# A change to a kernel

A Trainium2 kernel in raw Bass. Each change is traced through the code before it is run; then its result is given, and at the end why.

## The inputs

From the reference program:

~~~python
D_MODEL = 1024
BATCH = 1
SEQ = 256
DEPTH = 2
D_MIX = D_MODEL
HG_HEADS = 4
HG_DK = 128
HG_DV = 128
HG_W = HG_HEADS * HG_DV
HG_CHUNK = 64
NSA_HEADS = 8
NSA_KV_HEADS = 2
NSA_DH = 64
NSA_G = NSA_HEADS // NSA_KV_HEADS
NSA_W = NSA_HEADS * NSA_DH
KV_W = NSA_KV_HEADS * NSA_DH
CMP_BLOCK = 32
CMP_STRIDE = 16
CMP_HIDDEN = 128
SLC_BLOCK = 64
SLC_TOPK = 16
SLC_Q_BLOCK = 64
WINDOW = 512
Q_BLOCK = 128
FORCE_SCORE = 1e4
ROPE_THETA = 500000.0
ROPE_DIM = NSA_DH // 4
PLE_DIM = 256
RMS_EPS = 1e-6
IN_SPLITS = (HG_W,) * 5 + (NSA_W,) + (KV_W,) * 6 + (3 * NSA_HEADS, NSA_W)
IN_COLS = 5 * HG_W + NSA_W + 6 * KV_W + 3 * NSA_HEADS + NSA_W
N_EVEN = (DEPTH + 1) // 2
N_ODD = DEPTH // 2
LRU_WIDTH = D_MODEL // 2
LRU_HEADS = 8
LRU_HEAD_DIM = LRU_WIDTH // LRU_HEADS
LRU_CONV = 4
LRU_C = 8.0
LRU_MIN_RAD = 0.9
LRU_MAX_RAD = 0.999
SC_WIDTH = D_MODEL // 2
SC_CONV = 3
EVEN_IN = 2 * LRU_WIDTH + 3 * SC_WIDTH
SGU_WIDTH = D_MODEL // 2
SGU_HEADS = 8
CHUNK = 128
FOX_HEADS = 8
def setup_inputs(seed=0):
    out = dict(first_inputs(seed))
    for name, value in second_inputs(seed + 1).items():
        if name != "x":
            out[name + "_2"] = value
    return out
def setup_inputs(seed=0):
    import zlib
    import numpy as np
    out = dict(_drawn_inputs(seed))
    spreads = {}
    factors = {'hgrn_onorm_g': 4.602,
     'nsa_qnorm_g': 8.0,
     'nsa_knorm_g': 8.0,
     'cmp_pe': 4.902,
     'ple_norm_g': 5.378,
     'lru_ba_2': 8.0,
     'lru_bx_2': 5.257,
     'sgu_norm_2': 5.59,
     'fox_bf_2': 4.945,
     'sgu_b_2': 2.892}
    for name, (base, spread) in spreads.items():
        noise = np.random.default_rng([zlib.crc32(name.encode()), seed]).standard_normal(out[name].shape)
        drawn = base * np.exp(spread * noise) if base else spread * noise
        out[name] = __import__('jax').numpy.asarray(drawn.astype(out[name].dtype))
    for name, factor in factors.items():
        out[name] = (out[name] * factor).astype(out[name].dtype)
    return out
~~~

## The kernel

This version passes the check below. Parts that the changes do not touch are left out, as marked.

~~~python
from contextlib import ExitStack
import numpy as np
import concourse.bass as bass
from concourse import mybir
P = 128
T = 256
NT = T // P
D = 1024
ND = D // P
DEPTH = 2
HALF = 512
NH4 = HALF // P
# ... lines 13 to 21 left out
SLOTS = 3
PANEL = 2048
# ... lines 24 to 117 left out
    def put(key, src, c0, n, split=True):
# ... lines 119 to 134 left out
LOADS, LOAD_NO, SPLIT_NO = panel_plan()
LANDED = []
# ... lines 137 to 140 left out
def build(nc, a, out):
    fills = {}
    bank_fills = [0] * 8
    with ExitStack() as ctx:
        def sb(name, cols, dt=F32):
            return ctx.enter_context(nc.sbuf_tensor(name, [P, cols], dt))
        sems = {}
        def sem(name):
            if name not in sems:
                sems[name] = ctx.enter_context(nc.semaphore(name))
            return sems[name]
        PS = ctx.enter_context(nc.psum_tensor("ps", [P, 4096], F32))
        ps = [PS[:, 512 * b:512 * (b + 1)] for b in range(8)]
        psum_full = [sem(f"psum_full{b}") for b in range(8)]
        psum_free = [sem(f"psum_free{b}") for b in range(8)]
        panel_landed = [sem(f"panel_landed{s}") for s in range(SLOTS)]
# ... lines 157 to 161 left out
        def v3(t, n, off=0):
            w = t.shape[1] - off
            return t[:, off:off + w].rearrange("p (n w) -> p n w", n=n)
        H = sb("residual", ND * T)
        XH, XL = sb("input_high", ND * T, F32R), sb("input_low", ND * T, F32R)
        SQ = sb("squares", ND * T)
        RAW = sb("panels", SLOTS * PANEL)
        HI, LO = sb("panels_high", SLOTS * PANEL, F32R), sb("panels_low", SLOTS * PANEL, F32R)
        Y = UW = XF = SQ
# ... lines 171 to 203 left out
        SC = sb("cmp_scores", 256)
        SS = sb("small", 256)
        PCT = sb("cmp_probs_t", 256)
        VCB = sb("cmp_values", 512)
        HID = sb("cmp_hidden", 64)
        HIDV = sb("cmp_hidden_rep", P)
        KC = sb("cmp_k", 64)
        KCZ = sb("cmp_k_padded", 64)
# ... lines 212 to 217 stand in the diff
        raw, high_slots, low_slots = ([t[:, s * PANEL:(s + 1) * PANEL] for s in range(SLOTS)] for t in (RAW, HI, LO))
        def const(name):
            at, n = CONST_COLS[name]
            return CN[:, at:at + n]
        def vec(name, n=0, m=1):
            at = VEC_AT[name] + n
            return VC[:, at:at + m]
        h3, xf3, sq3, xh3, xl3 = (v3(t, ND) for t in (H, XF, SQ, XH, XL))
        ident = const("ident")
# ... lines 227 to 230 left out
        ac = v3(AC, 4)
        vh = v3(VH, NT)
# ... lines 233 to 248 left out
        vrows = v3(QN, 8)
        FINAL, OUT, TS = UK[:, :], KZ, SS[:, 0:8]
        def panel_size(n):
            name, l, *r = LOADS[n][0]
            return {"vv0": NKH * VV, "vv1": NKH * VV, "ff": ND * 8}.get(name, PANEL)
# ... lines 254 to 256 left out
        def free(name):
            return psum_free[fills[name][0]]
# ... lines 259 to 261 left out
        def bank(name):
            return ps[fills[name][0]]
# ... lines 264 to 286 left out
        sq_ready, sq_folded = sem("squares_ready"), sem("squares_folded")
# ... lines 288 to 305 left out
        kc_ready = sem("cmp_k_ready")
        cmp_shift_ready, cmp_exp_ready, cp_ready = (sem("cmp_shifted_ready"), sem("cmp_exp_ready"),
                                                    sem("cmp_probs_ready"))
        nmax_ready = sem("neg_max_ready")
        exps_ready = sem("exps_ready")
        p_ready = sem("probs_ready")
        sig_ready, gate_tanh_ready = sem("gate_sigmoids_ready"), sem("gate_tanh_ready")
# ... lines 313 to 318 stand in the diff
        down_done, half_done = sem("ffn_down_done"), sem("half_by_token_done")
        out_stored = sem("out_stored")
        gain_landed, token_out = sem("final_gain_landed"), sem("out_by_token_ready")
        token_squares, token_squares_added = sem("out_squares_ready"), sem("out_squares_added")
        token_rinv = sem("out_rinv_ready")
        dve_step, act_step = sem("vector_step"), sem("scalar_step")
        BF = sb("forget_bias", 1)
        glu = [v3(t, 4) for t in (SG, HZ)]
        ones, head_ones = const("ones"), const("head_ones")
# ... lines 328 to 331 left out
        unscaled_no = {n: i for i, n in enumerate(gains)}
# ... lines 333 to 336 left out
        ul, uh = ([U[:, (s * ND + c) * T:(s * ND + c + 1) * T] for c in range(ND)] for s in range(2))
        first_up = v3(KQ, 4)
        GH, GL = sb("ffn_hidden_high", 1024, F32R), sb("ffn_hidden_low", 1024, F32R)
        hidden = [v3(VH[:, par * 512:(par + 1) * 512], 2) for par in range(2)]
        gh3, gl3 = ([v3(t[:, par * 512:(par + 1) * 512], 2) for par in range(2)] for t in (GH, GL))
        block = ctx.enter_context(nc.Block())
        @block.tensor
        def _(pe):
# ... lines 345 to 352 left out
            def done(name, ins):
                order_of[name] = len(order_of)
                ins.then_inc(psum_full[fills[name][0]], 1)
                last_done[0] = name
            next_split = [SLOTS]
# ... lines 358 to 360 left out
            def freed(key, when, place):
                panel_free[key] = when
                while next_split[0] < len(SPLIT_KEYS):
                    q = next_split[0]
                    n = LOAD_NO[SPLIT_KEYS[q]]
                    before, loaded_before = SPLIT_KEYS[q - SLOTS], LOADS[n - SLOTS][0]
# ... lines 367 to 372 left out
            def landed(key):
                n = LOAD_NO[key]
                pe.wait_ge(panel_landed[n % SLOTS], LANDED[n])
            def split(key):
                pe.wait_ge(low_ready, SPLIT_NO[key] + 1)
            def raw_panel(key, nk=ND, n=512):
                return raw[LOAD_NO[key] % SLOTS][:, 0:nk * n].rearrange("p (k n) -> p k n", k=nk)
# ... lines 380 to 395 left out
            def small_chunk(dst, w3, col, x3, nk=ND, m=P):
                for k in range(nk):
                    ins = pe.matmul(dst, w3[:, k, col:col + m], x3[:, k, :], start=(k == 0), stop=(k == nk - 1))
                return ins
# ... lines 400 to 406 left out
            def two_chunks(name, b, key, mixed=None, normed=None):
# ... lines 408 to 412 left out
                done(name, ins)
                release(key)
            def first_two(names, b, keys, nidx, sum_bank=0, sum_at=None):
                x = [(uh[k], ul[k]) if nidx in gains else (xh3[:, k, :], xl3[:, k, :]) for k in range(ND)]
                for i in range(2):
# ... lines 418 to 420 left out
                    for k in range(ND):
# ... lines 422 to 427 left out
                        for j in range(2):
                            ins = product3(ps[b[i]][:, j * T:(j + 1) * T],
                                           [t[:, k, j * P:(j + 1) * P] for t in parts(keys[i])],
                                           x[k], k == 0 and j == 0, True, skip_group_check=True)
                    if names:
                        done(names[i], ins)
# ... lines 434 to 436 left out
            def tokens(names, b, keys, cols=HALF, between=None):
                for n in range(NT):
                    begin(names[n], b + n)
                for h, key in enumerate(keys):
                    split(key)
                    for n in range(NT):
                        ins = by_token(ps[b + n][:, 0:cols], parts(key, NKH, cols), n, h)
                        if h == 1:
                            done(names[n], ins)
# ... lines 446 to 453 left out
            def norm_sum(nidx, b=0, quarters=range(4)):
                for g in quarters:
                    if g == 0:
                        begin(f"ms{nidx}", b)
                    pe.wait_ge(sq_ready, 4 * nidx + g + 1)
                    for c in (2 * g, 2 * g + 1):
                        ins = pe.matmul(ps[b][:, 0:T], ones, sq3[:, c, :], start=(c == 0), stop=(c == ND - 1))
                    if g == 3:
                        done(f"ms{nidx}", ins)
# ... lines 463 to 471 stand in the diff
            pe.wait_ge(const_landed, 16)
            pe.wait_ge(x_landed, 32)
            for g in range(4):
                begin(f"x{g}", g)
                for j in range(4):
                    c, n = 2 * g + j // 2, j % 2
                    ins = pe.transpose(ps[g][:, j * P:(j + 1) * P], xt[:, n, c * P:(c + 1) * P], ident)
                done(f"x{g}", ins)
            def scores(tag, u, q, keys, forget=None):
# ... lines 481 to 483 left out
                for n in range(NT):
                    w, c = (n + 1) * P, n * P
                    for r in range(2):
                        h = slice(64 * r, 64 * r + 64)
                        pe.matmul(ps[b[r]][:, c:c + w], q[h, n * P:(n + 1) * P], keys[h, r, 0:w],
                                  start=(n == 0), stop=True, tile_position=(64 * r, 0), skip_group_check=True)
                for r in range(2):
                    diagonal = ps[b[r]][:, 0:512].rearrange("p (n s) -> p n s", n=2)[:, :, 0:P]
                    ins = pe.matmul(diagonal, IDB[:, :], NGB[:, :].unsqueeze(1).to_broadcast([P, 2, P]),
                                    start=False, stop=True, skip_group_check=True)
                    if forget is None:
                        done(f"{tag}S{r}_{u}", ins)
                if forget is not None:
# ... lines 497 to 503 stand in the diff
                bb = pidx % 2
                pe.wait_ge(p_ready, pidx + 1)
                begin(f"{tag}A{u}", 6)
                for r in range(2):
                    pe.transpose(ps[6][:, r * T:r * T + P], probs[bb][0][:, r, :], ident)
                    ins = pe.transpose(ps[6][:, r * T + P:(r + 1) * T], probs[bb][1][:, r, 0:P], ident)
                done(f"{tag}A{u}", ins)
                begin(f"{tag}B{u}", 7)
                for r in range(2):
                    ins = pe.transpose(ps[7][:, r * P:(r + 1) * P], probs[bb][1][:, r, P:T], ident)
                done(f"{tag}B{u}", ins)
            def values(tag, u, pidx, vals, o, start, close=None):
# ... lines 516 to 518 left out
                for r in range(2):
                    pe.matmul(o[64 * r:64 * r + 64, :], vals(0, r), pt_lo[bb][:, r, :],
                              start=start, stop=True, skip_group_check=True)
                    ins = pe.matmul(o[64 * r:64 * r + 64, P:T], vals(1, r), pt_hi[bb][:, r, :],
                                    start=False, stop=True, skip_group_check=True)
                if close:
                    done(close, ins)
            def output(tag, l):
                for g in range(4):
# ... lines 528 to 530 left out
                    for ks in (range(0, 4), range(4, ND)):
                        for j in range(2):
                            for k in ks:
                                if g == 0:
                                    pe.wait_ge(y_ready, 4 * l + k // 2 + 1)
                                ins = product3(ps[b][:, j * T:(j + 1) * T],
                                               [t[:, k, j * P:(j + 1) * P] for t in parts(key)],
                                               tuple(t[:, k * T:(k + 1) * T] for t in ((GH, GL) if k < 4 else (XH, XL))),
                                               k == 0 and j == 0, True, skip_group_check=True)
                    done(f"{tag}{g}", ins)
# ... lines 541 to 545 left out
            for g in range((NVT + 3) // 4):
                begin(f"vec{g}", 4 + g)
                for j in range(min(4, NVT - 4 * g)):
                    r = min(P, NVEC - (4 * g + j) * P)
                    ins = pe.transpose(ps[4 + g][:, j * P:j * P + r], vrows[0:r, 4 * g + j, :], ident[0:r, 0:r])
                done(f"vec{g}", ins)
# ... lines 552 to 554 left out
            for l in range(DEPTH):
# ... lines 556 to 775 left out
                def output_rows(g, ks):
# ... lines 777 to 780 left out
                    for j in range(2):
                        for k in ks:
                            pe.wait_ge(y_ready, 4 * l + k // 2 + 1)
                            ins = product3(ps[b][:, j * T:(j + 1) * T], [t[:, k, j * P:(j + 1) * P] for t in parts(key)],
                                           (xh3[:, k, :], xl3[:, k, :]), k == 0 and j == 0, True,
                                           skip_group_check=True)
# ... lines 787 to 820 left out
                for g in range(4):
# ... lines 822 to 825 left out
                    for j in range(2):
                        ins = small_chunk(ps[b][:, j * T:(j + 1) * T], raw_panel(("pp", l), 2, 1024),
                                          (2 * g + j) * P, ptr[:, l], nk=2)
                    done(f"pp{g}_{l}", ins)
# ... lines 830 to 835 left out
            for l in range(DEPTH):
                L = DEPTH + l
                todo = noting(L)
                if l == 0:
                    def panels(*names):
                        for name, b in names:
                            for g in range(2):
                                two_chunks(f"{name}{g}", b + g, (f"{name}{g}", L),
                                           normed=nidx if (name, g) == ("ga", 0) else None)
                    first_two(["xa0", "xa1"], (1, 2), [("xa0", L), ("xa1", L)], nidx, 0, (0, 7))
                    panels(("ga", 5))
                    pe.wait_ge(bd_landed, 64)
                    for name, w, b in (("lr", 0, (7, 0)), ("li", 512, (1, 2))):
                        for g in range(2):
# ... lines 850 to 855 left out
                            done(f"{name}{g}", ins)
                    panels(("cp", 3), ("vb", 5), ("bp", 1))
                    normed_last[nidx] = "bp1"
                else:
                    first_two(["fq0", "fq1"], (1, 2), [("fq0", L), ("fq1", L)], nidx, 0, (1, 2))
                    for g in range(2):
# ... lines 862 to 868 stand in the diff
                    pe.wait_ge(sgu_landed, 16)
                    for g in range(2):
                        begin(f"wt{g}", (7, 2)[g])
                        for j in range(4):
                            hd = 4 * g + j
                            ins = pe.transpose(ps[(7, 2)[g]][:, j * P:(j + 1) * P],
                                               PT[:, hd * P:(hd + 1) * P], ident)
                        done(f"wt{g}", ins)
                    todo(("wt",))
                    for g in range(2):
# ... lines 879 to 890 stand in the diff
                        begin(f"sg{g}", b)
                        for j in range(2):
                            for n in range(NT):
                                for r in range(2):
                                    hd = 4 * g + 2 * j + r
                                    s = j * T + n * P
# ... lines 897 to 899 left out
                        done(f"sg{g}", ins)
# ... lines 901 to 913 left out
                    def output_rows(g, ks):
                        key, b = (f"wo{g}", L), out_banks[g]
# ... lines 916 to 918 left out
                        for j in range(2):
                            for k in ks:
                                pe.wait_ge(y_ready, 4 * L + k // 2 + 1)
                                ins = product3(ps[b][:, j * T:(j + 1) * T], [t[:, k, j * P:(j + 1) * P] for t in parts(key)],
                                               (xh3[:, k, :], xl3[:, k, :]), k == 0 and j == 0, True,
                                               skip_group_check=True)
                        if ks[-1] == ND - 1:
                            done(f"wm_{l}_{g}", ins)
                            release(key)
                    unit(0)
                    for u in range(4):
# ... lines 930 to 932 left out
                        if u == 0:
# ... lines 934 to 937 left out
                            tokens(["fv0", "fv1"], 0, [("fv0", L), ("fv1", L)])
# ... lines 939 to 978 left out
                def down_by_token(par, w, close):
                    for n in range(NT):
                        t = slice(n * P, (n + 1) * P)
                        for h in range(2):
                            for k in range(2):
                                ins = product3(ps[4 + 2 * n + h][:, :], (gh3[par][:, k, t], gl3[par][:, k, t]),
                                               [part[:, k, h * 512:(h + 1) * 512] for part in w], False, True,
                                               skip_group_check=True)
# ... lines 987 to 990 left out
                def down(par, i, close=False, first=False):
# ... lines 992 to 1002 left out
                    for g in range(4):
                        if first:
                            begin(f"down{g}_{l}", 4 + g)
                        for j in range(2):
                            c = slice((2 * g + j) * P, (2 * g + j + 1) * P)
                            for k in range(2):
                                ins = product3(ps[4 + g][:, j * T:(j + 1) * T], [w[i][:, k, c] for i in range(2)],
                                               (gh3[par][:, k, :], gl3[par][:, k, :]),
                                               first and j == 0 and k == 0, True,
                                               skip_group_check=True)
# ... lines 1013 to 1046 left out
        def _(act):
            steps = [0]
            def link(ins):
                steps[0] += 1
                ins.then_inc(act_step, 1)
                act.wait_ge(act_step, steps[0])
            def f(dst, src, func, **kw):
                return nc.scalar.activation(dst, src, func, **kw)
            def copy_out(name, dst, src):
                full(act, name)
                nc.scalar.copy(dst, src).then_inc(free(name), 1)
            def high_part(n, slot, size=PANEL, when=None, landed=None):
                if landed is None:
                    landed = LANDED[n]
                act.wait_ge(panel_landed[n % SLOTS], landed)
                if when is not None:
                    act.wait_ge(*when)
                nc.scalar.copy(high_slots[slot][:, 0:size], raw[n % SLOTS][:, 0:size]).then_inc(high_ready, 1)
# ... lines 1065 to 1078 left out
            def input_high(nidx):
                for c in range(ND):
                    act.wait_ge(xf_ready, 8 * nidx + c + 1)
                    nc.scalar.copy(xh3[:, c, :], xf3[:, c, :]).then_inc(xh_ready, 1)
# ... lines 1083 to 1095 left out
            def square(g):
                f(sq3[:, 2 * g:2 * g + 2, :], h3[:, 2 * g:2 * g + 2, :], ACT.Square).then_inc(sq_ready, 1)
            def squares(nidx, ready, between=None, quarters=range(4)):
                if 3 in quarters and (nidx == 0 or nidx not in gains):
                    log_exp()
                for g in quarters:
# ... lines 1102 to 1104 left out
                    f(sq3[:, 2 * g:2 * g + 2, :], h3[:, 2 * g:2 * g + 2, :], ACT.Square).then_inc(sq_ready, 1)
# ... lines 1106 to 1109 left out
            def norm(nidx):
                full(act, f"ms{nidx}")
                f(RINV[:, :], bank(f"ms{nidx}")[:, 0:T], ACT.Ln, bias=EPSC[:, 0:1],
                  scale=1.0 / D).then_inc(free(f"ms{nidx}"), 1)
                drained(act, f"ms{nidx}")
# ... lines 1115 to 1117 left out
            def head_rinv(names, dst, width, n):
                for j, name in enumerate(names):
                    full(act, name)
                    w = n // len(names)
                    f(dst[:, j * w:(j + 1) * w], bank(name)[:, 0:w], ACT.Ln, bias=EPSC[:, 0:1],
                      scale=1.0 / width).then_inc(free(name), 1)
                drained(act, names[-1])
                return f(dst, dst, ACT.Exp, scale=-0.5)
            def exps(tag, u, pidx):
# ... lines 1127 to 1130 left out
                for r in range(2):
# ... lines 1132 to 1136 left out
                    ins.then_inc(free(name), 1)
# ... lines 1138 to 1161 left out
            for l in range(DEPTH):
# ... lines 1163 to 1194 left out
                for place, step, *arg in agenda[l]:
# ... lines 1196 to 1205 left out
                    elif step == "copy":
                        name, dst = f"{arg[0]}_{l}", dest[arg[0]]
                        copy_out(name, dst, bank(name)[:, 0:dst.shape[1]])
                        if arg[0] == "nq1":
                            drained(act, name)
                            f(SQ[:, 0:1024], QN[:, :], ACT.Square).then_inc(qsq_ready, 1)
                    elif step == "blocks":
# ... lines 1213 to 1219 left out
                        ins.then_inc(free(name), 1)
# ... lines 1221 to 1225 left out
                    elif step == "gates":
                        for n in range(NT):
# ... lines 1228 to 1230 left out
                            f(gates[:, n, :], bank(name)[:, 2 * P:VV], ACT.Exp, scale=-1.0).then_inc(free(name), 1)
# ... lines 1232 to 1240 left out
                    elif step == "k_pad":
# ... lines 1242 to 1248 left out
                        ins.then_inc(free(name), 1)
# ... lines 1250 to 1262 left out
                    elif step == "o_square":
# ... lines 1264 to 1266 left out
                        f(SQ[:, 0:1024], QP[:, :], ACT.Square).then_inc(osq_ready, 1)
# ... lines 1268 to 1272 left out
                    elif step == "cmp_softmax":
                        act.wait_ge(cmp_shift_ready, l + 1)
                        f(SC[:, :], SC[:, :], ACT.Exp).then_inc(cmp_exp_ready, 1)
# ... lines 1276 to 1305 left out
                for g in range(4):
# ... lines 1307 to 1309 left out
                    f(Y[:, s], bank(name)[:, :], ACT.Sigmoid).then_inc(free(name), 1)
# ... lines 1311 to 1315 left out
            for l in range(DEPTH):
                if l == 0:
# ... lines 1318 to 1332 left out
                    for g in range(2):
                        full(act, f"ga{g}")
                        f(SG[:, g * 512:(g + 1) * 512], bank(f"ga{g}")[:, :],
                          ACT.Gelu_apprx_tanh).then_inc(free(f"ga{g}"), 1)
                        split_after(f"ga{g}")
                    for name, dst, bias in (("lr", HZ, "lru_ba_2"), ("li", NZ, "lru_bx_2")):
                        for g in range(2):
# ... lines 1340 to 1344 left out
                            ins.then_inc(free(f"{name}{g}"), 1)
# ... lines 1346 to 1374 left out
                else:
# ... lines 1376 to 1387 left out
                    for g in range(2):
# ... lines 1389 to 1391 left out
                        nc.scalar.copy(kz[64:128, g, 1, :, :], src[64:128]).then_inc(free(f"fk{g}"), 1)
# ... lines 1393 to 1397 left out
                    for place, step, *arg in agenda[DEPTH + l]:
# ... lines 1399 to 1402 left out
                        elif step == "zg":
                            for n in range(NT):
                                full(act, f"zg{n}")
                                f(QN[:, n * 512:(n + 1) * 512], bank(f"zg{n}")[:, :],
                                  ACT.Gelu_apprx_tanh).then_inc(free(f"zg{n}"), 1)
# ... lines 1408 to 1421 left out
                        elif step == "zu":
                            g = arg[0]
                            full(act, f"zu{g}")
                            f(SG[:, g * 512:(g + 1) * 512], bank(f"zu{g}")[:, :],
                              ACT.Gelu_apprx_tanh).then_inc(free(f"zu{g}"), 1)
# ... lines 1427 to 1514 left out
        def _(dve):
            steps = [0]
            V = nc.vector
            def step(ins):
                steps[0] += 1
                ins.then_inc(dve_step, 1)
            def settle():
                dve.wait_ge(dve_step, steps[0])
            def link(ins):
                step(ins)
                settle()
            def wide(col, shape):
                return col.to_broadcast(shape)
            def normed(nidx, gain, g0):
# ... lines 1529 to 1531 left out
                def chunk_low(c):
                    dve.wait_ge(xh_ready, 8 * nidx + c + 1)
                    V.tensor_tensor(xl3[:, c, :], xf3[:, c, :], xh3[:, c, :].bitcast(F32),
                                    ALU.subtract).then_inc(xn_ready, 1)
# ... lines 1536 to 1542 left out
            def unscaled_low(nidx, g):
                for c in (2 * g, 2 * g + 1):
                    dve.wait_ge(uh_ready, 8 * unscaled_no[nidx] + c + 1)
                    V.scalar_tensor_tensor(ul[c], h3[:, c, :], vec(gains[nidx][0], gains[nidx][1] + c),
                                           uh[c].bitcast(F32), ALU.mult, ALU.subtract).then_inc(u_ready, 1)
# ... lines 1548 to 1553 left out
            def scale_out(name, dst, factor=None):
                full(dve, name)
                scaled(dst, bank(name)[:, :], factor).then_inc(free(name), 1)
            def mixed_low(m, i):
                s = slice(i * 512, (i + 1) * 512)
                dve.wait_ge(yh_ready, 4 * m + i + 1)
                high, low = (GH, GL) if m == DEPTH and i < 2 else (XH, XL)
                V.tensor_tensor(low[:, s], Y[:, s], high[:, s].bitcast(F32), ALU.subtract).then_inc(y_ready, 1)
            def low_part(n, slot, count, size=PANEL):
                dve.wait_ge(high_ready, count)
                V.tensor_tensor(low_slots[slot][:, 0:size], raw[n % SLOTS][:, 0:size], high_slots[slot][:, 0:size].bitcast(F32),
                                ALU.subtract).then_inc(low_ready, 1)
            next_low = [0]
            def split_low(place, most=len(SPLIT_KEYS)):
                while next_low[0] < most and next_low[0] in high_from and high_from[next_low[0]] <= place:
                    q = next_low[0]
                    n = LOAD_NO[SPLIT_KEYS[q]]
                    low_part(n, q % SLOTS, q + 1, panel_size(n))
# ... lines 1572 to 1584 left out
            def normalise(tag, u, pidx, gate=None):
# ... lines 1586 to 1592 left out
                                         s4.rearrange("p (n r) -> p n r", n=NT), gate, ALU.mult))
                for n in range(NT):
                    w = (n + 1) * P
                    ins = V.tensor_tensor(probs[bb][n], probs[bb][n],
                                          s4[:, 2 * n:2 * n + 2].unsqueeze(2).to_broadcast([P, 2, w]), ALU.mult)
                ins.then_inc(p_ready, 1)
            def fold(nidx, g):
# ... lines 1600 to 1609 stand in the diff
                V.tensor_tensor(H[:, s], H[:, s], bank(name)[:, :], ALU.add).then_inc(free(name), 1)
            def add_odd_output(nidx):
                add_quarter("wm_1_0", 0)
                split_after("wm_1_0")
                unscaled_low(nidx, 0)
                add_quarter("wm_1_1", 1)
# ... lines 1616 to 1653 left out
            step(V.memset(ZR[:, :], 0.0))
            dve.wait_ge(const_landed, 16)
            V.tensor_copy(IDB[:, :], ident)
            step(V.tensor_copy(NGB[:, :], const("causal_neg")))
            for g in range(4):
                full(dve, f"x{g}")
                V.tensor_copy(H[:, g * 512:(g + 1) * 512], bank(f"x{g}")[:, :]).then_inc(free(f"x{g}"), 1)
# ... lines 1661 to 1701 left out
            for l in range(DEPTH):
# ... lines 1703 to 1718 left out
                def level(n, g):
# ... lines 1720 to 1731 left out
                    elif n == NBLK_LVL:
# ... lines 1733 to 1736 left out
                        ins.then_inc(free(name), 1)
# ... lines 1738 to 1763 left out
                for place, kind, *arg in agenda[l]:
# ... lines 1765 to 1809 left out
                    elif kind == "hidden":
# ... lines 1811 to 1813 left out
                        V.tensor_tensor(HID[:, :], bank(f"hid_{l}")[:, 0:64], SS[:, 0:64],
                                        ALU.mult).then_inc(free(f"hid_{l}"), 1)
                        drained(dve, f"hid_{l}")
                        V.tensor_copy(HIDV[:, :].rearrange("p (g r c) -> p g r c", g=2, r=4),
                                      HID[:, 32:64].rearrange("p (g c) -> p g c", g=2).unsqueeze(2)
                                      .to_broadcast([P, 2, 4, 16])).then_inc(hidden_ready, 1)
                    elif kind == "cmp_kv":
                        full(dve, f"vc_{l}")
                        V.tensor_tensor(v3(VCB, 8), const("head16").unsqueeze(2).to_broadcast([P, 8, 64]),
                                        bank(f"vc_{l}")[:, 0:64].unsqueeze(1).to_broadcast([P, 8, 64]),
                                        ALU.mult).then_inc(free(f"vc_{l}"), 1)
# ... lines 1825 to 1837 left out
                    elif kind == "cmp_softmax":
# ... lines 1839 to 1846 left out
                        V.tensor_tensor(s4, by_tile("cmp_neg"),
                                        bank(name)[:, 0:256].rearrange("p (n h c) -> p n h c", n=NT, h=8),
                                        ALU.add).then_inc(free(name), 1)
                        drained(dve, name)
                        link(V.tensor_reduce(r2, s3, AX_X, ALU.max))
                        V.tensor_tensor(s3, s3, r2.unsqueeze(2).to_broadcast([P, 16, 16]),
                                        ALU.subtract).then_inc(cmp_shift_ready, 1)
# ... lines 1854 to 1868 left out
                    elif kind == "on_half":
                        name = f"on0_{l}"
                        full(dve, name)
                        V.scalar_tensor_tensor(Y[:, 1024:1536], bank(name)[:, :], 0.5, NZ[:, 0:512],
                                               ALU.mult, ALU.mult).then_inc(free(name), 1)
# ... lines 1874 to 1890 left out
                    elif kind == "on":
                        name = f"on1_{l}"
                        full(dve, name)
                        V.scalar_tensor_tensor(Y[:, 1536:2048], bank(name)[:, :], 0.5, NZ[:, 512:1024],
                                               ALU.mult, ALU.mult).then_inc(free(name), 1)
# ... lines 1896 to 1910 left out
                for g in range(4):
# ... lines 1912 to 1915 left out
                    V.tensor_tensor(H[:, s], H[:, s], Y[:, s], ALU.add).then_inc(h_ready, 1)
# ... lines 1917 to 1925 left out
            for l in range(DEPTH):
                if l == 0:
# ... lines 1928 to 1955 left out
                    link(V.tensor_tensor(UW[:, 0:1024], QN[:, :], QN[:, :], ALU.mult))
                    V.scalar_tensor_tensor(QR[:, :], UW[:, 0:1024], 1.0, QR[:, :], ALU.add,
# ... lines 1958 to 1960 left out
                    for c in range(4):
                        s = slice(c * T, (c + 1) * T)
                        step(V.tensor_tensor_scan(UW[:, 1024 + c * T:1024 + (c + 1) * T], QN[:, s], QR[:, s], 0.0,
                                                  ALU.mult, ALU.add))
# ... lines 1965 to 1967 left out
                    settle()
                    for g in range(2):
                        s = slice(g * 512, (g + 1) * 512)
                        V.tensor_tensor(Y[:, s], UW[:, 1024 + g * 512:1024 + (g + 1) * 512], SG[:, s],
# ... lines 1972 to 1975 left out
                    for g in range(2):
                        drained(dve, f"cp{g}")
                        full(dve, f"vb{g}")
                        V.tensor_tensor(QP[:, g * 512:(g + 1) * 512], bank(f"vb{g}")[:, :],
                                        KQ[:, g * 512:(g + 1) * 512], ALU.mult).then_inc(free(f"vb{g}"), 1)
# ... lines 1981 to 1988 left out
                    settle()
                    for g in range(2):
                        full(dve, f"bp{g}")
                        V.tensor_tensor(Y[:, 1024 + g * 512:1024 + (g + 1) * 512], bank(f"bp{g}")[:, :],
                                        AD[:, g * 512:(g + 1) * 512], ALU.mult).then_inc(free(f"bp{g}"), 1)
# ... lines 1994 to 1996 left out
                        mixed_low(DEPTH, i)
                    split_after("bp1")
                else:
                    split_after("down3_0")
                    normed(nidx, "mix1_norm_2", 0)
                    for name in ("fq0", "fq1", "fk0", "fk1"):
# ... lines 2003 to 2012 stand in the diff
                    link(V.tensor_scalar(SC[0:8, :], SC[0:8, :], 0.0, None, ALU.min))
                    dve.wait_ge(act_part, 5)
# ... lines 2015 to 2024 stand in the diff
                            row_max("f", arg[0], 8 * DEPTH + arg[0])
                        elif kind == "normalise":
                            normalise("f", arg[0], 8 * DEPTH + arg[0])
                        elif kind == "zg":
                            dve.wait_ge(act_part, 6)
                            V.tensor_reduce(NT16[:, :], NZ[:, :].rearrange("p (q d) -> p q d", d=64), AX_X,
                                            ALU.add).then_inc(dve_part, 1)
                        elif kind == "zg_norm":
                            dve.wait_ge(act_part, 7)
                            V.tensor_tensor(QN[:, :].rearrange("p (q d) -> p q d", d=64),
                                            QN[:, :].rearrange("p (q d) -> p q d", d=64),
                                            NT16[:, :].unsqueeze(2).to_broadcast([P, 16, 64]),
                                            ALU.mult).then_inc(sgu_ready, 1)
                        elif kind == "wt":
                            for g in range(2):
                                full(dve, f"wt{g}")
                                V.tensor_tensor(AD[:, g * 512:(g + 1) * 512].rearrange("p (j t) -> p j t", j=4),
                                                v3(bank(f"wt{g}"), 4),
                                                const("upper").unsqueeze(1).to_broadcast([P, 4, P]),
                                                ALU.mult).then_inc(free(f"wt{g}"), 1)
                        elif kind in ("sg0", "sg1"):
# ... lines 2046 to 2049 left out
                            for j in range(2):
                                c = 2 * g + j
                                ins = V.scalar_tensor_tensor(
                                    v3(HZ, 4)[:, c, :].rearrange("p (n t) -> p n t", n=NT),
                                    bank(kind)[:, j * T:(j + 1) * T].rearrange("p (n t) -> p n t", n=NT),
                                    vec("sgu_norm_2", c), v3(AC, 4)[:, c:c + 1, :].to_broadcast([P, NT, P]),
                                    ALU.mult, ALU.add)
                            ins.then_inc(free(kind), 1)
# ... lines 2058 to 2066 left out
                        elif kind == "fo":
                            g = arg[0]
                            full(dve, f"fo{g}")
                            V.tensor_copy(Y[:, 1024 + g * 512:1024 + (g + 1) * 512],
                                          bank(f"fo{g}")[:, :]).then_inc(free(f"fo{g}"), 1)
# ... lines 2072 to 2086 left out
                def rounds(par, i, first=False, last=False):
# ... lines 2088 to 2138 left out
                    V.tensor_tensor(gl3[par], hidden[par], gh3[par].bitcast(F32), ALU.subtract).then_inc(act_ready, 1)
# ... lines 2140 to 2149 left out
            for n in range(NT):
                b = fills[f"res{n}0"][0]
                dve.wait_ge(token_squares, n + 1)
                V.tensor_tensor(TS[:, 4 + n:5 + n], TS[:, 2 * n:2 * n + 1], TS[:, 2 * n + 1:2 * n + 2],
                                ALU.add).then_inc(token_squares_added, 1)
# ... lines 2155 to 2165 left out
        def _(sp):
# ... lines 2167 to 2173 left out
            def load_panel(n):
# ... lines 2175 to 2191 left out
                for c, m in parts:
                    sp.dma_start(dst[:, :, at:at + m],
                                 w[:, c:c + m].rearrange("(k p) n -> p k n", p=P)).then_inc(panel_landed[n % SLOTS], 16)
# ... lines 2195 to 2206 left out
            sp.dma_start(BF[0:8, 0:1], a["fox_bf_2"].rearrange("a h -> h a")).then_inc(bias_landed, 16)
            def ffn(l):
                n0, q0 = LOAD_NO[("gate", l, 0)], SPLIT_NO[("gate", l, 0)]
                def round_loads(par, i):
                    for kind in range(3):
# ... lines 2212 to 2220 left out
                        sp.dma_start(dst, src).then_inc(panel_landed[n % SLOTS], 16)
# ... lines 2222 to 2227 left out
            for n, (key, *_) in enumerate(LOADS):
# ... lines 2229 to 2244 left out
                if name == "fk0":
                    sp.dma_start(FINAL, a["final_norm_2"].unsqueeze(0).to_broadcast([P, D])).then_inc(gain_landed, 16)
                    sp.dma_start(PT[:, 0:1024].rearrange("p (h s) -> p h s", h=8),
                                 a["sgu_w_2"][0].rearrange("h t s -> t h s")).then_inc(sgu_landed, 16)
                    for h in range(8):
                        r, c = h % 2, h // 2
                        sp.dma_start(AC[64 * r:64 * r + 64, c * P:(c + 1) * P],
                                     a["sgu_b_2"][0, h:h + 1, :].to_broadcast([64, P])).then_inc(bt_landed, 16)
# ... lines 2253 to 2275 left out
~~~

## The check

Each version is built for the chip and then run in the instruction-level simulator with its race detector on. The run must end, and the outputs must be finite and agree with the reference within bounds. A version can fail by a data race, a semaphore race, a deadlock, NaN or inf, wrong values, a read of memory that it has not written, or a refusal by the build. The simulator fills memory that was never written with NaN and refuses most reads of bytes that still belong to an earlier tile.

## Change 1, to the kernel above

~~~diff
--- before.py
+++ after.py
@@ -212,6 +212,10 @@
         NM = sb("neg_max", 8)
         SM = sb("prob_sums", 8)
         PP = FK
+        FP = VCB[:, 0:T]
+        FWT = sb("forget_weights", ND * 40, F32R)
+        FW = FWT[:, :].rearrange("p (k n) -> p k n", k=ND)
+        ONR = sb("ones_rounded", P, F32R)
         HP = NZ[:, 0:256]
         ZR = sb("zeros", P)
         NT16 = sb("head_stats", 16)
@@ -313,6 +317,7 @@
         conv_ready = sem("conv_first_tap_ready")
         act_part = sem("scalar_part_ready")
         dve_part = sem("vector_part_ready")
+        forget_weights_ready = sem("forget_weights_ready")
         forget_ready, sgu_ready, y_ready = sem("forget_ready"), sem("sgu_ready"), sem("mixed_ready")
         taps_ready, first_back_done = sem("ffn_first_taps_ready"), sem("ffn_second_taps_done")
         silu_ready, act_ready = sem("ffn_silu_ready"), sem("ffn_hidden_ready")
@@ -463,9 +468,7 @@
             def folded_sum(nidx, b=0):
                 begin(f"ms{nidx}", b)
                 pe.wait_ge(sq_folded, nidx)
-                for c in range(2):
-                    ins = pe.matmul(ps[b][:, 0:T], ones, sq3[:, c, :], start=(c == 0), stop=(c == 1))
-                done(f"ms{nidx}", ins)
+                done(f"ms{nidx}", pe.matmul(ps[b][:, 0:T], ones, sq3[:, 0, :], start=True, stop=True))
             def product(name, b, n, lhs, rhs):
                 begin(name, b)
                 done(name, pe.matmul(ps[b][:, 0:n], lhs, rhs, start=True, stop=True))
@@ -497,7 +500,7 @@
                     for r in range(2):
                         for n in range(NT):
                             w, c = (n + 1) * P, n * P
-                            ins = pe.matmul(ps[b[r]][:, c:c + w], ones[0:8, :], forget[:, r, 0:w],
+                            ins = pe.matmul(ps[b[r]][:, c:c + w], ONR[:, :], forget[:, r, 0:w],
                                             start=False, stop=True, skip_group_check=True)
                         done(f"{tag}S{r}_{u}", ins)
             def turn(tag, u, pidx):
@@ -862,7 +865,13 @@
                         two_chunks(f"fk{g}", 3 + g, (f"fk{g}", L), normed=nidx if g == 0 else None)
                     landed(("ff", L))
                     begin("fl", 7)
-                    done("fl", small_chunk(ps[7][0:8, 0:T], raw_panel(("ff", L), ND, 8), 0, xf3, m=8))
+                    pe.wait_ge(forget_weights_ready, 1)
+                    for k in range(ND):
+                        pe.matmul(ps[7][0:40, 0:T], FW[:, k, :], xh3[:, k, :], start=(k == 0), stop=True,
+                                  skip_group_check=True)
+                        ins = pe.matmul(ps[7][0:40, T:2 * T], FW[:, k, :], xl3[:, k, :], start=False, stop=True,
+                                        skip_group_check=True)
+                    done("fl", ins)
                     release(("ff", L))
                     tokens(["zg0", "zg1"], 0, [("zg0", L), ("zg1", L)])
                     todo(("zg",))
@@ -879,12 +888,12 @@
                         two_chunks(f"zu{g}", 5 + g, (f"zu{g}", L))
                         todo(("zu", g))
                     todo(("zg_norm",))
-                    pe.wait_ge(forget_ready, 1)
+                    pe.wait_ge(forget_ready, 2)
                     drained(pe, "fq1")
                     drained(pe, "fk1")
                     def unit(u):
                         scores("f", u, QR[:, u * T:(u + 1) * T], kz[:, u // 2, :, u % 2, :],
-                               UW[0:8, :].rearrange("p (h t) -> p h t", h=8)[:, 2 * u:2 * u + 2, :])
+                               v3((GH, GL)[u // 2], 4)[:, 2 * (u % 2):2 * (u % 2) + 2, :])
                         todo(("scores", u))
                     def mix_tokens(g):
                         b = 6 + g
@@ -1600,10 +1609,10 @@
                 dve.wait_ge(sq_ready, 4 * nidx + g + 1)
                 settle()
                 ins = V.tensor_tensor(SQ[:, 0:512], SQ[:, 0:512], SQ[:, g * 512:(g + 1) * 512], ALU.add)
+                step(ins)
                 if g == 3:
-                    ins.then_inc(sq_folded, 1)
-                else:
-                    step(ins)
+                    settle()
+                    V.tensor_tensor(SQ[:, 0:T], SQ[:, 0:T], SQ[:, T:2 * T], ALU.add).then_inc(sq_folded, 1)
             def add_quarter(name, g):
                 full(dve, name)
                 s = slice(g * 512, (g + 1) * 512)
@@ -2003,10 +2012,22 @@
                         if name[:2] == "fq":
                             scale_out(name, QR[:, int(name[2]) * 512:(int(name[2]) + 1) * 512], 0.125)
                         split_after(name)
+                        if name == "fq1":
+                            n = LOAD_NO[("ff", DEPTH + l)]
+                            src = raw[n % SLOTS][:, 0:ND * 8].rearrange("p (k n) -> p k n", k=ND)
+                            step(V.memset(FWT[:, :], 0.0))
+                            dve.wait_ge(panel_landed[n % SLOTS], LANDED[n])
+                            settle()
+                            link(V.tensor_copy(FW[:, :, 0:8], src))
+                            V.tensor_tensor(FW[:, :, 32:40], src, FW[:, :, 0:8].bitcast(F32),
+                                            ALU.subtract).then_inc(forget_weights_ready, 1)
+                    step(V.memset(FP, 0.0))
+                    step(V.tensor_copy(ONR[:, :], ones))
                     dve.wait_ge(bias_landed, 16)
                     full(dve, "fl")
-                    V.tensor_scalar(SC[0:8, :], bank("fl")[0:8, 0:T], BF[0:8, 0:1], None,
-                                    ALU.add).then_inc(free("fl"), 1)
+                    link(V.tensor_scalar(SC[0:8, :], bank("fl")[0:8, 0:T], BF[0:8, 0:1], None, ALU.add))
+                    link(V.tensor_tensor(SC[0:8, :], SC[0:8, :], bank("fl")[0:8, T:2 * T], ALU.add))
+                    V.tensor_tensor(SC[0:8, :], SC[0:8, :], bank("fl")[32:40, 0:T], ALU.add).then_inc(free("fl"), 1)
                     drained(dve, "fl")
                     V.scalar_tensor_tensor(SS[0:8, :], SC[0:8, :], -1.0, SC[0:8, :], ALU.mult,
                                            ALU.min).then_inc(dve_part, 1)
@@ -2015,10 +2036,12 @@
                     link(V.tensor_tensor(SC[0:8, :], SS[0:8, :], SC[0:8, :], ALU.subtract))
                     link(V.tensor_tensor_scan(PCT[0:8, :], ones[0:8, 0:1].to_broadcast([8, T]), SC[0:8, :], 0.0,
                                               ALU.mult, ALU.add))
-                    V.tensor_tensor(UW[0:8, :].rearrange("p (h t) -> p h t", h=8),
-                                    PCT[0:8, :].unsqueeze(1).to_broadcast([8, 8, T]),
-                                    ident[0:8, 0:8].unsqueeze(2).to_broadcast([8, 8, T]),
-                                    ALU.mult).then_inc(forget_ready, 1)
+                    link(V.tensor_copy(FP[0:8, :].bitcast(F32R), PCT[0:8, :]))
+                    link(V.tensor_tensor(FP[32:40, :], PCT[0:8, :], FP[0:8, :], ALU.subtract))
+                    for i, t in enumerate((GH, GL)):
+                        V.tensor_tensor(v3(t, 4), FP.unsqueeze(1).to_broadcast([P, 4, T]),
+                                        const("sum_of_four")[:, 4 * i:4 * i + 4].unsqueeze(2).to_broadcast([P, 4, T]),
+                                        ALU.mult).then_inc(forget_ready, 1)
                     split_after("fl")
                     for place, kind, *arg in agenda[DEPTH + l]:
                         if kind == "scores":
~~~

### Trace

1. Hunks in order.
 - Buffers: FP aliases VCB columns 0:256; FWT is 320 F32R columns with view FW [P, 8, 40]; ONR is 128 F32R columns.
 - New semaphore `forget_weights_ready`.
 - `folded_sum`: one matmul on chunk 0 of SQ.
 - `scores`: forget term is contracted over 128 partitions with ONR.
 - "fl": 16 matmuls into bank 7, partitions 0:40, both column halves.
 - PE waits `forget_ready` 2; `unit` reads GH/GL instead of UW.
 - `fold`: extra halving add on SQ.
 - DVE after fq1: builds FW from the raw "ff" panel. Before the wait for "fl": FP memset, ONR copy; after it, three adds from bank 7.
 - DVE after the scan: high and low parts into FP, then products with `sum_of_four` into GH and GL.

2. Fold. Do the numbers and the order hold? After g=3, SQ[:, 0:512] holds the sum of four quarters, which are chunks 0+2+4+6 and 1+3+5+7. `step(ins)` and `settle()` finish that add. Then `V.tensor_tensor(SQ[:, 0:T], SQ[:, 0:T], SQ[:, T:2 * T], ALU.add).then_inc(sq_folded, 1)` makes the total. `sq_folded` still rises by one per norm, matching `pe.wait_ge(sq_folded, nidx)`. sq3[:, 0, :] is columns 0:256. The single matmul has start and stop True and carries the `done` increment.

3. Does the DVE get stuck waiting for "ff"? The new DVE line is `dve.wait_ge(panel_landed[n % SLOTS], LANDED[n])` after fq1. The PE consumes fq0, fq1, fk0, fk1, ff. If the loads follow that order, "ff" reuses the raw slot of the panel three places before, fq1. The raw fq1 was split before the PE could produce fq1, and the DVE has already passed `full` for fq1 inside `scale_out`. The fk0 and fk1 loads before it on the SP queue reuse slots of still earlier panels. The exact plan and the SP waits near `if name == "fk0":` are left out, so this rests on the printed consumption order; no printed wait there points forward to the DVE.

4. Does the wait meet other increments? The next load into that slot must follow `release(("ff", L))`, which follows "fl", which follows `pe.wait_ge(forget_weights_ready, 1)`. That increment is on the last DVE reader of the raw panel. So neither the count nor the raw bytes can move past the DVE early, even though the PE no longer reads that panel itself.

5. FW contents. `step(V.memset(FWT[:, :], 0.0))`, then `settle()`, then the linked copy to columns 0:8 of each k, then raw minus high into 32:40. Columns 8:32 are zero. All writers of FWT have an F32R output. The last write carries the semaphore, and the earlier two were waited for by `settle` and `link`, so the PE sees all 40 columns.

6. Bank 7 accumulation. k=0: the first matmul has start=True at [0:40, 0:256]. As the Trainium skill's page on PSUM states, it clears the bits of the whole 2 KiB bank over the quadrants written, here 0 and 1. The second matmul at columns 256:512 has start=False, finds clear bits and overwrites. k=3 adds to both halves; k=7 does likewise, and its second matmul carries "fl". The output is 512 fp32, exactly one bank. Both matmuls use the same 40-column weights, hence the same row tile.

7. Are xh3 and xl3 ready for "fl"? `two_chunks(f"fk{g}", ..., normed=nidx if g == 0 else None)` comes earlier on the PE and reads the normed input, and the `tokens` for zg follow. The body of `two_chunks` is left out, but its `normed` argument stands for that wait, and the gain-scaled `first_two` uses uh/ul instead. The dropped xf3 read takes no wait with it.

8. DVE sum. Row 0:8, columns 0:T is WH·xh; columns T:2T is WH·xl; rows 32:40, columns 0:T is WL·xh. The three are added with links between them, and only the last has `free("fl")`, so the count stays one. Is the operand pair legal? The third add takes SC at partition 0 and PSUM at partition 32: one PSUM tensor input only. The Trainium skill's page on VectorE describes the compiler's start-partition refusal for SBUF inputs, and only one input is in SBUF. WL·xl is dropped, a second-order term.

9. FP. memset covers all 128 partitions; the following `link` also waits for it and for ONR. Rows 0:8 receive the rounded scan. `V.tensor_tensor(FP[32:40, :], PCT[0:8, :], FP[0:8, :], ALU.subtract)` has both SBUF inputs at partition 0; only the output moves to 32. It is linked before the products. Earlier readers of VCB are layer 1's compressed-value matmuls, long before on the PE, and the DVE has waited for many later PE results.

10. `sum_of_four`. Is the mask right? Its definition is left out. The compressed rows are laid out `"p (g r c) -> p g r c", g=2, r=4`, so p = 64g + 16r + c. A matrix summing over r has column 16g + c, so column j<8 is one at p = j, 16+j, 32+j, 48+j. FP is nonzero only at 0:8 and 32:40, so column j picks high and low of head j exactly. A p % 32 layout would do the same. Columns 0:4 go to GH and 4:8 to GL.

11. Units. u=0: GH heads 0,1; u=1: GH heads 2,3; u=3: GL index 2:4, heads 6,7. Shape v3(GH, 4) is [P, 4, 256], and `forget[:, r, 0:w]` with w 128 or 256 fits. Each head slice is contracted with ones over 128 partitions, all finite: high plus low. ONR is [P, 128], so all 128 query rows are written, as the score banks need.

12. Hazards on GH/GL. Before: the l=0 feed-forward matmuls read them; the DVE has passed down3_0 and then waited for "fl", which the PE issues and completes later than all of those. After: the l=1 feed-forward writes of GH by ScalarE and GL by the DVE. ScalarE takes every `fS{r}_{u}` bank through `exps`, whose increment sits on the last forget matmul of that r; the DVE follows ScalarE through the probabilities. `mixed_low` uses GH/GL only for m == DEPTH, so layer DEPTH+1 does not touch them.

13. Semaphore `forget_ready`: two DVE increments, PE waits for 2, so both tiles are complete. Another waiter for 1 might stand in left-out lines; none is printed.

14. Precision and space. High and low F32R parts keep the cumulative sum close to fp32. New space is 1280 + 512 = 1792 bytes per partition; the total cannot be formed from the printed lines.

15. Weighing: no fault was found. The riskiest new access is the DVE's read of the raw "ff" panel, closed by `dve.wait_ge(panel_landed[n % SLOTS], LANDED[n])` before and `pe.wait_ge(forget_weights_ready, 1)` ahead of the release. What remains open is the hidden `sum_of_four` columns, the load order and the space total. The forecast is a pass.

Verdict before the run: it passes the check (chance of passing: 77 in 100).

### Result

The version was refused by the build.

~~~text
AssertionError: memset: ap has dtype dt.float32r, which MEMSET cannot write (the compiler back end fails NEFF generation with NCC_IXCG864, an ISA check); memset a float32 bitcast of the access pattern instead, ap.bitcast(dt.float32), which fills it with the constant's float32 bits (a float32r matmul truncates the low 12 mantissa bits of whatever the tile holds)
  line 2296, in kernel: build(nc, args, out)
  line 1523, in build: @block.vector
  line 2018, in _: step(V.memset(FWT[:, :], 0.0))
~~~

## Trying a fix

The message refuses a memset whose output has dtype float32r. Its last frame, line 2018, is `step(V.memset(FWT[:, :], 0.0))`; 1523 and 2296 only lead there. The change declares `FWT` with `F32R` and clears all its ND * 40 = 320 columns through that dtype, so the refusal comes while the kernel is built, before any data moves. Step 5 of the trace counted the F32R output of all writers as sound; for the copy and the subtraction it is, for a memset it is not. The zeros must stay: columns 8:32 of each k have no other writer, and the matmuls read all 40. A repair can write the same bytes through a float32 view. Zero has only zero bits, so the truncation named in the message leaves it zero. The change's other memset, on `FP`, already has a float32 output.

~~~diff
--- before.py
+++ after.py
@@ -2016,5 +2016,5 @@
                             n = LOAD_NO[("ff", DEPTH + l)]
                             src = raw[n % SLOTS][:, 0:ND * 8].rearrange("p (k n) -> p k n", k=ND)
-                            step(V.memset(FWT[:, :], 0.0))
+                            step(V.memset(FWT[:, :].bitcast(F32), 0.0))
                             dve.wait_ge(panel_landed[n % SLOTS], LANDED[n])
                             settle()
~~~

The bitcast gives the memset a float32 output over the same 320 columns, and `step` with the later `settle` keeps its place and count. No space is added. What remains is what the refusal may have hidden: the left-out `sum_of_four` columns, the load order behind the wait for "ff", the 40-partition output in bank 7, and any check that a float32r matmul reads only bytes written as float32r. None has a printed sign against it, so a pass is likelier. Chance of passing: 80 in 100.

The patched version passed the check.

The run confirms that the float32 view removes the refusal and that the rest of the change passes the check; the patched version was not run on a chip. The patch cures the fault for the check: the same zero bytes are written by an instruction that the build accepts, with the same `step` and the later `settle()`. It gives up nothing of the change. A copy of zeros from `ZR`, 40 columns broadcast over the eight k of `FW`, would avoid the refused memset too.

## Why change 1 failed

The rule that decides the case is about the dtype of the operand: a memset may not write through a float32r access pattern. It comes from the build's message. Before the change these lines had no such tile to clear: "fl" read the raw panel through `small_chunk`, and the printed `V.memset(ZR[:, :], 0.0)` fills a tile that `sb` makes with its default dtype.

On a chip. The build refuses this version, so no program exists and nothing reaches a chip.

The trace in hindsight. Step 5 went wrong. It quoted `step(V.memset(FWT[:, :], 0.0))` and then treated as reassurance the very property that is refused. It assumed that whatever `tensor_copy` and `tensor_tensor` may write, memset may write too, and checked only waits and column coverage.

The printed code gave grounds for doubt: `FWT` is declared F32R, while the other printed memsets, `V.memset(ZR[:, :], 0.0)` and `V.memset(FP, 0.0)`, fill tensors declared with the default dtype. No printed line of the passing kernel memsets a float32r tile. That contrast marks the operand as new; the prohibition itself is known only from the message.

Step 10's arithmetic on `sum_of_four` rested on a guessed layout of a constant whose definition is not printed. The patched version keeps that use and passes, so it was no fault, but the step proved less than it claimed. Step 8 checked operand legality for the third add, and the same question was never put to the memset. Step 15 then found no fault, and its list of open points did not hold the memset, so its forecast of a pass was wrong.

To carry over. Check the dtype of the access pattern given to each memset, whatever constant it writes: MEMSET cannot write float32r. A memset of the float32 bitcast is accepted, and it fills the tile with the constant's float32 bits, of which a float32r matmul truncates the low 12 mantissa bits; zero loses nothing by that.
